# A change to a kernel

A Trainium2 kernel in Tile. Each change is traced through the code before it is run; then its result is given, and at the end why.

## The inputs

From the reference program:

~~~python
D_MODEL = 1024
BATCH = 1
SEQ = 1024
DEPTH = 2
DEC_BATCH = 8
DEC_SEQ = 8
PAST_LEN = 1024
PAGE_SIZE = 128
CONV_DIM = D_MODEL // 2
CONV_WIDTH = 31
SB_HEADS = 8
SB_HEAD_DIM = 64
SB_DIM = SB_HEADS * SB_HEAD_DIM
SB_BIAS_INIT = -6.0
Q_BLOCK = 128
SC_DIM = D_MODEL // 2
SC_WIDTH = 3
POOL_DIM = D_MODEL // 2
POOL_WINDOWS = (2, 4, 8, 16)
POOL_GROUP = POOL_DIM // len(POOL_WINDOWS)
POOL_MAX = max(POOL_WINDOWS)
FFN_DIM = ((-(-8 * D_MODEL // 3) + 255) // 256) * 256
N_EVEN = (DEPTH + 1) // 2
N_ODD = DEPTH // 2
EPS = 1e-6
kernel_name = "hybrid_conformer_stickbreak_shortconv_pool_decode_step"
~~~

The reference program's inputs, by name, type and shape:

~~~text
x_prompt: float32 [1, 1024, 1024]
x_sample: float32 [8, 8, 1024]
cache_k: float32 [1, 80, 128, 8, 64]
cache_v: float32 [1, 80, 128, 8, 64]
state_conformer: float32 [1, 8, 30, 512]
state_shortconv: float32 [1, 8, 2, 512]
state_pool: float32 [1, 8, 15, 512]
page_table: int32 [8, 8]
norm_mix_g: float32 [2, 1024]
norm_ffn_g: float32 [2, 1024]
norm_final_g: float32 [1024]
w_in_even: float32 [1, 1024, 2560]
conv_a_w: float32 [1, 31, 512]
conv_a_b: float32 [1, 512]
ln_a_g: float32 [1, 512]
ln_a_b: float32 [1, 512]
sb_bias: float32 [1, 8]
w_out_even: float32 [1, 1024, 1024]
w_in_odd: float32 [1, 1024, 2048]
conv_c_w: float32 [1, 3, 512]
pool_w: float32 [1, 4, 128, 128]
pool_scale: float32 [1, 512]
w_out_odd: float32 [1, 1024, 1024]
w_ffn_in: float32 [2, 1024, 5632]
w_ffn_out: float32 [2, 2816, 1024]
~~~

## The kernel

This version passes the check below. Parts that the changes do not touch are left out, as marked.

~~~python
from contextlib import ExitStack
import concourse.bass as bass
import concourse.tile as tile
from concourse import mybir
from concourse._compat import with_exitstack
from concourse.masks import make_identity
F = mybir.dt.float32
FR = mybir.dt.float32r
I32 = mybir.dt.int32
AF = mybir.ActivationFunctionType
OP = mybir.AluOpType
PSUM = bass.MemoryType.PSUM
DRAM = bass.MemoryType.DRAM
D = 1024
SEQ = 1024
NS = 64
T = SEQ + NS
KC = D // 128
FFN = 2816
NF = FFN // 128
CW = 31
EPS = 1e-6
EXT = CW - 1 + SEQ
SCW = 8 + CW - 1
def f32(ap):
    return ap.bitcast(F)
class Grp:
    def __init__(self, c0, c1, w):
        self.c0, self.c1, self.n, self.w = c0, c1, c1 - c0, w
        self.blocks = [(a, min(a + w, c1 - c0)) for a in range(0, c1 - c0, w)]
        self.t0, self.t1 = c0 // 128, -(-c1 // 128)
        self.cs = slice(c0, c1)
HALF = 512
GA = Grp(0, HALF, 512)
GB = Grp(HALF, T, 288)
GT = Grp(0, T, 364)
def parts(g, acc, *flat):
    k = sum(b - a == g.w for a, b in g.blocks)
    yield (acc[:, 0:k, :g.w],) + tuple(f[:, 0:k * g.w].rearrange("p (b n) -> p b n", b=k) for f in flat)
    if k < len(g.blocks):
        yield (acc[:, k, :g.n - k * g.w],) + tuple(f[:, k * g.w:g.n] for f in flat)
@with_exitstack
def trunk_kernel(ctx, tc, x_prompt, x_sample, cache_k, cache_v, state_conformer, state_shortconv, state_pool,
                 page_table, norm_mix_g, norm_ffn_g, norm_final_g, w_in_even, conv_a_w, conv_a_b, ln_a_g, ln_a_b,
                 sb_bias, w_out_even, w_in_odd, conv_c_w, pool_w, pool_scale, w_out_odd, w_ffn_in, w_ffn_out,
                 y_p, y_s, k_p, v_p, k_s, v_s, conv_p, conv_s, sc_p, sc_s, pool_p, pool_s):
    nc = tc.nc
    pe, act, dve, pool, sp = nc.tensor, nc.scalar, nc.vector, nc.gpsimd, nc.sync
    consts = ctx.enter_context(tc.tile_pool(name="consts", bufs=1))
    wpool = ctx.enter_context(tc.tile_pool(name="wpool", bufs=3))
    hpool = ctx.enter_context(tc.tile_pool(name="hpool", bufs=1))
    dram = ctx.enter_context(tc.tile_pool(name="dram", bufs=1, space=DRAM))
    ctx.enter_context(tc.manual_schedule())
    gstack = ExitStack()
    tmpbox = [gstack.enter_context(tc.tile_pool(name="tmpg", bufs=4, side="right")), 640]
    def tmp():
        return tmpbox[0].tile([128, tmpbox[1]], F, name="tmp")
    ident = consts.tile([128, 128], F, name="ident")
    make_identity(nc, ident)
    ones = consts.tile([128, 128], F, name="ones")
    dve.memset(ones, 1.0)
    eps = consts.tile([128, 1], F, name="eps")
    dve.memset(eps, EPS)
    par = consts.tile([128, 200], F, name="par")
    CONVW, MIXG, FFNG, FING, CONVB, LNG, LNB, SCWT, PSC = 0, 124, 140, 156, 164, 168, 172, 176, 188
    ss = consts.tile([128, 1152], F, name="ss")
    pool.memset(ss, 0.0)
    rr = consts.tile([128, T], F, name="rr")
    rstd = consts.tile([128, 9], F, name="rstd")
    nw = consts.tile([128, 2, 9], F, name="nw")
    hb = hpool.tile([128, KC, T], F, name="hb")
    park = dram.tile([128, KC, T], F, name="park")
    def pc(c):
        return par[:, c:c + 1]
    seq = []
    def add_in(w, c0):
        seq.append((w.rearrange("(k p) n -> p k n", p=128)[:, :, c0:c0 + 128], 8))
    def add_out(w, g, o):
        seq.append((w.rearrange("(k p) n -> p k n", p=128)[:, 2 * g:2 * g + 2, o * 512:o * 512 + 512], 2))
    def add_ffn(l):
        for g in range(NF // 2 + 1):
            if g < NF // 2:
                for f in (2 * g, 2 * g + 1):
                    add_in(w_ffn_in[l], f * 128)
                    add_in(w_ffn_in[l], FFN + f * 128)
            if g:
                for o in range(2):
                    add_out(w_ffn_out[l], g - 1, o)
    EVEN = [(j, c) for c in range(4) for j in (0, 1, 2, 3)] + [(4, c) for c in range(4)]
    for _ in range(2):
        for j, c in EVEN:
            add_in(w_in_even[0], 512 * j + c * 128)
    for _ in range(2):
        for n in range(8):
            add_in(w_out_even[0], n * 128)
        add_ffn(0)
    ODD = [(j, c) for c in range(4) for j in (3, 1, 2, 0)]
    for j, c in ODD:
        add_in(w_in_odd[0], j * 512 + c * 128)
    for n in range(8):
        add_in(w_out_odd[0], n * 128)
    add_ffn(1)
    stage, hls = {}, {}
    nxt = [0, 0]
    def w_load(upto):
        while nxt[0] < min(upto, len(seq)):
            i = nxt[0]
            src, kt = seq[i]
            stage[i] = wpool.tile([128, 1024], F, name="stage", bufs=3)
            sp.dma_start(stage[i].rearrange("p (k n) -> p k n", k=kt), src)
            nxt[0] += 1
    def w_split(upto):
        while nxt[1] < min(upto, len(seq)):
            i = nxt[1]
            w_load(i + 1)
            st = stage.pop(i)
            hl = wpool.tile([128, 2, 1024], FR, name="hl", bufs=3)
            act.activation(hl[:, 0], st, AF.Copy)
            for c in (slice(0, 512), slice(512, 1024)):
                pool.tensor_tensor(hl[:, 1, c], st[:, c], f32(hl[:, 0, c]), op=OP.subtract)
            hls[i] = hl.rearrange("p s (k n) -> p s k n", k=seq[i][1])
            nxt[1] += 1
    wj = [0]
    def w_next(live=0):
        j = wj[0]
        wj[0] += 1
        w_split(j + 3 - live)
        w_load(j + 6 - live)
        return hls.pop(j)
    def mm3(g, acc, wh, wl, x, first, last):
        for s, (w, xi) in enumerate(((wh, 0), (wh, 1), (wl, 0))):
            for b, (c0, c1) in enumerate(g.blocks):
                pe.matmul(acc[:, b, :c1 - c0], w, x[:, xi, c0:c1],
                          start=first and s == 0, stop=last and s == 2)
    def split(dst, src, g=None):
        if g is None:
            act.activation(dst[:, 0], src, AF.Copy)
            dve.tensor_tensor(dst[:, 1], src, f32(dst[:, 0]), op=OP.subtract)
        else:
            act.activation(dst[:, 0], src, AF.Copy, scale=g)
            dve.scalar_tensor_tensor(dst[:, 1], src, g, f32(dst[:, 0]), op0=OP.mult, op1=OP.subtract)
    def add_squares(g, src, first):
        if first:
            act.activation(ss[:, g.cs], src, AF.Square)
            return
        t = tmp()
        act.activation(t[:, :g.n], src, AF.Square)
        pool.tensor_tensor(ss[:, g.cs], ss[:, g.cs], t[:, :g.n], op=OP.add)
    def norm_cols(ps, count, t0, t1):
        m = ps()
        c = slice(t0, t1)
        for t in range(t0, t1):
            pe.matmul(m[:, t:t + 1], ss[:, t * 128:t * 128 + 128], ones[:, 0:1], start=True, stop=True)
        r = rstd[:, c]
        act.activation(r, m[:, c], AF.Sqrt, bias=eps, scale=1.0 / count)
        dve.tensor_scalar(nw[:, 0, c], m[:, c], 1.0 / count, EPS, op0=OP.mult, op1=OP.add)
        dve.reciprocal(r, r)
        dve.tensor_tensor(nw[:, 1, c], r, r, op=OP.mult)
        dve.tensor_tensor(nw[:, 1, c], nw[:, 1, c], nw[:, 0, c], op=OP.mult)
        dve.tensor_scalar(nw[:, 1, c], nw[:, 1, c], -0.5, 1.5, op0=OP.mult, op1=OP.add)
        dve.tensor_tensor(r, r, nw[:, 1, c], op=OP.mult)
    def norm_a(g, ps, count):
        norm_cols(ps, count, g.t0, g.t1)
        k = g.t1 - g.t0
        dg = tmp()
        dve.tensor_tensor(dg[:, :k * 128].rearrange("p (t n) -> p t n", t=k),
                          ident[:, None, :].to_broadcast([128, k, 128]),
                          rstd[:, g.t0:g.t1, None].to_broadcast([128, k, 128]), op=OP.mult)
        return dg
    def spread(g, ps, src, scale):
        for c0 in range(0, g.n, 512):
            c1 = min(c0 + 512, g.n)
            m = ps()
            pe.matmul(m[:, :c1 - c0], ones, src[:, c0:c1], start=True, stop=True)
            act.activation(rr[:, g.c0 + c0:g.c0 + c1], m[:, :c1 - c0], AF.Copy, scale=scale)
    def norm_b(g, ps, dg):
        spread(g, ps, dg, 1.0)
    def scaled(g, dst, acc):
        for a, d, r in parts(g, acc, dst, rr[:, g.cs]):
            dve.tensor_tensor(d, a, r, op=OP.mult)
    def added(g, dst, acc):
        for a, d in parts(g, acc, dst):
            dve.tensor_tensor(d, a, d, op=OP.add)
    post = []
    late = []
    def flush():
        todo, low_parts = post[:], late[:]
        post.clear()
        late.clear()
        for f in todo + low_parts:
            f()
    K0 = list(range(KC))
    def block(g, a, h, x, ks=K0, mid=None, slot=None):
        for i, k in enumerate(ks):
            if i == 4 and mid:
                mid()
            if slot and i in (2, 4, 6):
                slot()
            mm3(g, a, h[:, 0, k], h[:, 1, k], x[k], k == ks[0], k == ks[-1])
    def pair(g, accs, x, ks, hooks, slot=None):
        st = ((accs(), w_next()), (accs(), w_next(1)))
        for i, k in enumerate(ks):
            for a, h in st:
                mm3(g, a, h[:, 0, k], h[:, 1, k], x[k], k == ks[0], k == ks[-1])
            for f in hooks.get(k, []):
                f()
            if slot and i < KC - 1:
                slot()
        return st[0][0], st[1][0]
    flow = []
    def bg():
        while flow:
            try:
                next(flow[0])
                return
            except StopIteration:
                flow.pop(0)
    def drain():
        while flow:
            for piece in flow[0]:
                assert piece is not None
            flow.pop(0)
    def run_in(g, accs, x, evacs, hooks, ks=K0, tail=(lambda: None,) * 2):
        a0, a1 = pair(g, accs, x, K0, hooks)
        evacs[0](a0)
        evacs[1](a1)
        for i, e in enumerate(evacs[2:]):
            h = w_next()
            a = accs()
            end = i == len(evacs) - 3
            block(g, a, h, x, ks if end else K0, flush)
            if end:
                tail[0]()
            e(a)
            if end:
                tail[1]()
        flush()
    lowq = []
    def low(n=0):
        while len(lowq) > n:
            lowq.pop(0)()
    def prep(g, x, n, gain, squares=False):
        o, i = x[n][:, :, :g.n], hb[:, n, g.cs]
        act.activation(o[:, 0], i, AF.Copy, scale=gain)
        if squares:
            add_squares(g, i, n == 0)
        lowq.append(lambda: dve.scalar_tensor_tensor(o[:, 1], i, gain, f32(o[:, 0]), op0=OP.mult, op1=OP.subtract))
    def mix_operand(g, x, ks):
        for c in ks:
            split(x[c][:, :, :g.n], hb[:, c, g.cs])
            sp.dma_start(hb[:, c, g.cs], park[:, c, g.cs])
    def run_out(g, accs, x, gcol, ks=K0, slot=lambda: None):
        def fin(n, a):
            added(g, hb[:, n, g.cs], a)
            add_squares(g, hb[:, n, g.cs], n == 0)
        a0, a1 = pair(g, accs, x, ks, {}, slot)
        fin(0, a0)
        fin(1, a1)
        for n in range(2, 6):
            slot()
            h = w_next()
            a = accs()
            block(g, a, h, x, ks, slot=slot)
            fin(n, a)
        slot()
        a0, a1 = pair(g, accs, x, K0, {k: [lambda k=k: prep(g, x, k, pc(gcol + k)), lambda: low(0)]
                                       for k in range(6)}, slot)
        w_split(wj[0] + 3)
        for n, a in ((6, a0), (7, a1)):
            fin(n, a)
            prep(g, x, n, pc(gcol + n))
            low(1)
        low()
    def norm_hooks(g, ps, count=D, at=(4, 6)):
        box = {}
        def fa():
            box["d"] = norm_a(g, ps, count)
        return {at[0]: [fa], at[1]: [lambda: norm_b(g, ps, box["d"])]}
    def out_block(g, a, h, i, hh):
        for k in range(2):
            mm3(g, a, h[:, 0, k, i * 128:i * 128 + 128], h[:, 1, k, i * 128:i * 128 + 128], hh[:, k], k == 0, k == 1)
    def run_ffn(g, accs, ps, hidp, x, last, sig=False, slot=lambda: None):
        G = NF // 2
        n = g.n
        hid = {}
        gate = {}
        def ev_g(a):
            t = tmp()
            scaled(g, t[:, :n], a)
            if sig:
                s = tmp()
                act.activation(s[:, :n], t[:, :n], AF.Sigmoid)
                pool.tensor_tensor(t[:, :n], t[:, :n], s[:, :n], op=OP.mult)
            else:
                act.activation(t[:, :n], t[:, :n], AF.Silu)
            gate["t"] = t
        def ev_u(f, a):
            if f // 2 not in hid:
                hid[f // 2] = hidp.tile([128, 2, 2, n], FR, name="hid")
            dst = hid[f // 2][:, f % 2]
            t = tmp()
            scaled(g, t[:, :n], a)
            u = gate.pop("t")
            def fin():
                pool.tensor_tensor(t[:, :n], t[:, :n], u[:, :n], op=OP.mult)
                act.activation(dst[:, 0], t[:, :n], AF.Copy)
                late.append(lambda: dve.tensor_tensor(dst[:, 1], t[:, :n], f32(dst[:, 0]), op=OP.subtract))
            post.append(fin)
        def one(f, which):
            h = w_next()
            a = accs()
            block(g, a, h, x, slot=slot)
            flush()
            ev_g(a) if which == 0 else ev_u(f, a)
            slot()
        for q in range(G + 1):
            if q < G:
                for f in (2 * q, 2 * q + 1):
                    if f == 0:
                        run_in(g, accs, x, [ev_g, lambda a: ev_u(0, a)], norm_hooks(g, ps))
                        slot()
                        continue
                    one(f, 0)
                    one(f, 1)
            if q == G:
                flush()
                flush()
                last(hid.pop(q - 1))
            elif q:
                hh = hid.pop(q - 1)
                for o in range(2):
                    h = w_next()
                    for i in range(4):
                        a = accs()
                        out_block(g, a, h, i, hh)
                        added(g, hb[:, o * 4 + i, g.cs], a)
                        if o == 0 and i == 1:
                            flush()
                        slot()
    pt = consts.tile([1, 64], I32, name="pt")
    def page_to(t, src, j):
        r = sp.value_load(pt[0:1, j:j + 1], min_val=0, max_val=cache_k.shape[1] - 1)
        sp.dma_start(t, src[0, bass.ds(r, 1)].rearrange("o t h d -> (o t) (h d)"))
    brow = consts.tile([128, 2], F, name="brow")
    bh = consts.tile([128, 2, 8], F, name="bh")
    late8 = consts.tile([128, 8], F, name="late8")
    early = consts.tile([128, 8], F, name="early")
    sel = consts.tile([128, 64], F, name="sel")
    halo = consts.tile([128, 4, CW - 1], F, name="halo")
    ip = consts.tile([128, 8], I32, name="ip")
    ij = consts.tile([128, 8], I32, name="ij")
# ... lines 352 to 367 left out
    x1p = x1stack.enter_context(tc.tile_pool(name="x1b", bufs=1, side="right"))
    x1 = [x1p.tile([128, 2, GB.n], FR, name=f"x1_{c}") for c in range(KC)]
    astack = ExitStack()
    x1ap = astack.enter_context(tc.tile_pool(name="x1a", bufs=1, side="right"))
    x1a = [x1ap.tile([128, 2, GA.n], FR, name=f"x1a_{c}") for c in range(KC)]
    pstack = ExitStack()
    mp = pstack.enter_context(tc.tile_pool(name="mp", bufs=2, space=PSUM))
    accstack = ExitStack()
    accbox = {}
    def acc_pool(g, bufs):
        accstack.close()
        accbox["p"] = accstack.enter_context(tc.tile_pool(name=f"acc{g.c0}_{g.n}", bufs=bufs, space=PSUM))
        accbox["g"] = g
    def accs():
        return accbox["p"].tile([128, len(accbox["g"].blocks), 512], F, name="acc")
    def ms():
        return mp.tile([128, 512], F, name="m")
    acc_pool(GA, 3)
    kstack = ExitStack()
    kp_ = kstack.enter_context(tc.tile_pool(name="kpool", bufs=1))
    kall = kp_.tile([128, 4, T], F, name="kall")
# ... lines 389 to 391 left out
    st = ststack.enter_context(tc.tile_pool(name="start", bufs=1, side="right"))
    pr1 = st.tile([128, 128], F, name="pr1")
    pr2 = st.tile([128, 128], F, name="pr2")
# ... lines 395 to 397 left out
    def load_x(hf, t):
        c = slice(hf * 512, hf * 512 + 512)
        xt[hf, t] = st.tile([128, D // 2], F, name="xt", bufs=10)
        if t < 8:
            sp.dma_start(xt[hf, t], x_prompt[0, t * 128:t * 128 + 128, c])
        else:
            sp.dma_start(xt[hf, t][:64], x_sample.rearrange("b q c -> (b q) c")[:, c])
# ... lines 405 to 408 left out
    for src, c0, n in ((norm_ffn_g.rearrange("l (c p) -> (l c) p", p=128), FFNG, 16),
                       (norm_final_g.rearrange("(c p) -> c p", p=128), FING, 8),
                       (conv_a_b.rearrange("l (c p) -> (l c) p", p=128), CONVB, 4),
                       (ln_a_g.rearrange("l (c p) -> (l c) p", p=128), LNG, 4),
                       (ln_a_b.rearrange("l (c p) -> (l c) p", p=128), LNB, 4),
                       (conv_c_w[0].rearrange("j (c p) -> (j c) p", p=128), SCWT, 12),
# ... lines 415 to 420 left out
    def rest():
        m = ms()
        pe.transpose(m[:, 0:124], pr1[:124], ident[:124, :124])
        pe.transpose(m[:, 124:192], pr2[:68], ident[:68, :68])
        dve.tensor_copy(par[:, 0:MIXG], m[:, 0:MIXG])
        dve.tensor_copy(par[:, FFNG:192], m[:, FFNG:192])
# ... lines 427 to 458 left out
    def tok(ap):
        return ap.rearrange("p (b q) -> p b q", b=8)
    glu_done = set()
    held = {}
    rowp = {}
    def rescaled(g, t, a):
        if a is None:
            dve.tensor_tensor(t[:, :g.n], t[:, :g.n], rr[:, g.cs], op=OP.mult)
        else:
            scaled(g, t[:, :g.n], a)
    def ev_av(g, c):
        def f(a, t=None):
            held["v"] = tmp() if t is None else t
            rescaled(g, held["v"], a)
        return f
    def ev_ag(g, c):
        def f(a, s=None):
            t, s = held.pop("v"), tmp() if s is None else s
            rescaled(g, s, a)
# ... lines 478 to 495 left out
        return f
    def rows_out(g, src, dst_p, dst_s, hp):
        kt = tmp().rearrange("p (t c) -> p t c", t=5)
        m = ms()
# ... lines 500 to 510 left out
    def ev_q(g, hp):
        return lambda a: scaled(g, qall[:, hp, g.cs], a)
    def ev_k(g, hp):
        def f(a):
            scaled(g, kall[:, hp, g.cs], a)
            post.append(lambda: rows_out(g, kall[:, hp, g.cs], k_p, k_s, hp))
        return f
    def ev_v(g, hp):
        def f(a):
            t = tmp()
            scaled(g, t[:, :g.n], a)
            post.append(lambda: rows_out(g, t, v_p, v_s, hp))
        return f
    OFF = 5
    def conv_a(ep, cp):
        g, last = GA, []
        for c in range(4):
# ... lines 528 to 530 left out
            ext = ep.tile([128, CW - 1 + HALF], F, name="ext")
            a2 = ep.tile([128, HALF], F, name="a2", bufs=2)
            acc = cp.tile([128, 512], F, name="cacc", bufs=2)
            pool.memset(ext[:, 0:CW - 1], 0.0)
            act.activation(ext[:, CW - 1:], a, AF.Copy)
            def otap(j):
                t = a2 if j == 0 else ep.tile([128, HALF], F, name="tapb", bufs=2)
                act.activation(t, ext[:, j:j + HALF], AF.Copy, scale=pc(CONVW + j * 4 + c))
                if j:
                    pool.tensor_tensor(a2, a2, t, op=OP.add)
# ... lines 541 to 557 left out
    def conv_b(ep, cp):
        stc = {}
        def load_state(c):
            stc[c] = ep.tile([128, 2, 128], F, name="stc", bufs=2)
            for i in range(2):
                sp.dma_start(stc[c][:120, i], state_conformer[0, 4 * i:4 * i + 4, :, c * 128:c * 128 + 128]
                             .rearrange("b r c -> (b r) c"))
        load_state(0)
        for c in range(4):
            assert (GB.c0, c) in glu_done
            a, s = aall[:, c, HALF:SEQ], tok(aall[:, c, SEQ:T])
            ext = ep.tile([128, CW - 1 + HALF + 8 * SCW], F, name="ext")
            es = ext[:, CW - 1 + HALF:].rearrange("p (b r) -> p b r", b=8)
            acc = cp.tile([128, 512], F, name="cacc")
# ... lines 572 to 575 left out
            def tap(o, i, j):
                w = pc(CONVW + j * 4 + c)
                if j == 0:
                    dve.tensor_scalar(o, i, w, pc(CONVB + c), op0=OP.mult, op1=OP.add)
                else:
                    dve.scalar_tensor_tensor(o, i, w, o, op0=OP.mult, op1=OP.add)
            LATE = 6
# ... lines 583 to 604 left out
        n, cs = g.n, g.cs
        for i in range(3):
            pool.tensor_tensor(ss[:, cs], ss[:, cs] if i else aall[:, 0, cs], aall[:, i + 1, cs], op=OP.add)
        for _ in range(4):
# ... lines 609 to 619 left out
        for _ in range(3):
# ... lines 621 to 638 left out
    def attention(g):
        i0, i1 = g.t0, g.t0 + 4
        NKEY = 128 * i1
        units = [(h, i) for h in range(8) for i in range(i1 - 1, i0 - 1, -1)]
        with ExitStack() as es_:
            pa = es_.enter_context(tc.tile_pool(name=f"pa{g.c0}", bufs=1))
            zp = es_.enter_context(tc.tile_pool(name=f"zp{g.c0}", bufs=1, space=PSUM, side="right"))
            op_ = es_.enter_context(tc.tile_pool(name=f"op{g.c0}", bufs=1, space=PSUM, side="right"))
            qz = [pa.tile([128, HALF], FR, name=f"qz{i}") for i in range(2)]
# ... lines 648 to 650 left out
            def operands(h):
                hp, hh = divmod(h, 2)
                r, o = slice(hh * 64, hh * 64 + 64), slice(64 - hh * 64, 128 - hh * 64)
                k = kt_[h] = pa.tile([128, NKEY], FR, name="kt", bufs=2)
                q = qa[h] = pa.tile([128, HALF], FR, name="qa", bufs=2)
# ... lines 656 to 663 left out
            def load_v(h):
                vrow[h] = pa.tile([128, i1, 64], F, name="vrow", bufs=2)
                sp.dma_start(vrow[h], v_p[0, 0].rearrange("(t p) h d -> p t h d", p=128)[:, 0:i1, h])
            bt, qt, wt = {}, {}, {}
            def s1(u):
# ... lines 669 to 673 left out
                z = zp.tile([128, 1 if g is GA else 2, 512], F, name="z2")
# ... lines 675 to 678 left out
                q = qt[u] = pa.tile([128, NKEY], F, name="q2", bufs=2)
                be = bt[u] = pa.tile([128, NKEY], F, name="be", bufs=2)
# ... lines 681 to 684 left out
            def s2(u):
                n = 128 * (units[u][1] + 1)
                be, q = bt[u], qt.pop(u)
                e = q[:, n - 128:n][:, ::-1]
                dve.tensor_tensor_scan(e, e, ident[:, ::-1], 0.0, op0=OP.mult, op1=OP.max)
                if n > 128:
                    e = q[:, 0:n - 128][:, ::-1]
                    dve.tensor_tensor_scan(e, e, ones[:, 0:1].to_broadcast([128, n - 128]), q[:, n - 128:n - 127],
                                           op0=OP.mult, op1=OP.mult)
                dve.tensor_tensor(be[:, 0:n - 1], be[:, 0:n - 1], q[:, 1:n], op=OP.mult)
            def s3(u):
                i = units[u][1]
                be = bt.pop(u)
                w = wt[u] = pa.tile([128, i1, 128], F, name="wt")
                for j0 in range(0, i + 1, 4):
                    n = min(4, i + 1 - j0)
                    m = ms().rearrange("p (j n) -> p j n", j=4)
                    for j in range(n):
                        pe.transpose(m[:, j], be[:, (j0 + j) * 128:(j0 + j) * 128 + 128], ident)
                    act.activation(w[:, j0:j0 + n], m[:, :n], AF.Copy)
            def s4(u):
                h, i = units[u]
                hp, hh = divmod(h, 2)
                w = wt.pop(u)
                o = op_.tile([64, 128], F, name="o2")
                for j in range(i + 1):
                    pe.matmul(o, vrow[h][:, j], w[:, j], start=j == 0, stop=j == i)
                act.activation(qall[hh * 64:hh * 64 + 64, hp, i * 128:i * 128 + 128], o, AF.Copy)
# ... lines 713 to 738 left out
    def sample():
        units = [(bp, kb, b2) for bp in range(4) for kb in range(3) for b2 in range(2)]
        kpages = [(2 * bp + b2) * 8 + 3 * kb + i for bp, kb, b2 in units for i in range((3, 3, 2)[kb])]
        NK = 1032
        NB = (384, 384, 264)
        with ExitStack() as es_:
            sa = es_.enter_context(tc.tile_pool(name="sa", bufs=1))
            zp = es_.enter_context(tc.tile_pool(name="zps", bufs=1, space=PSUM, side="right"))
            op_ = es_.enter_context(tc.tile_pool(name="ops", bufs=1, space=PSUM, side="right"))
            kst = {}
            KP = 6
            def load_k(upto):
                while len(kst) < min(upto, 64):
                    j = kpages[len(kst)]
                    kst[j] = sa.tile([128, 512], F, name="kst", bufs=KP)
                    page_to(kst[j], cache_k, j)
            qb = sa.tile([128, 2, 576], FR, name="qb")
            pool.memset(f32(qb), 0.0)
            vnew = sa.tile([128, 512], F, name="vnew")
            pool.memset(vnew[64:128], 0.0)
            sp.dma_start(vnew[0:64], v_s.rearrange("a b q h d -> (a b q) (h d)"))
            def fill_q(bp):
                t = qb.rearrange("p b (h x) -> p b h x", h=4)
                for hh in range(2):
                    r = slice(hh * 64, hh * 64 + 64)
                    i = qall[r, :, SEQ + 16 * bp:SEQ + 16 * bp + 16].rearrange("p h (b q) -> p b h q", b=2)
                    o = [t[r, :, :, 64 * s + 8 * hh:64 * s + 8 * hh + 8] for s in range(2)]
                    act.activation(o[0], i, AF.Copy)
                    dve.tensor_tensor(o[1], i, f32(o[0]), op=OP.subtract)
            vst, nv = {}, [0]
            def load_v(upto):
                while nv[0] < min(upto, 32):
                    i = nv[0]
                    nv[0] += 1
                    vst[i] = sa.tile([128, 2, 512], F, name="vst", bufs=2)
                    for k in range(2):
                        page_to(vst[i][:, k], cache_v, 2 * i + k)
            z, zs, bet, qf, kth = {}, {}, {}, {}, {}
            def trans(u, pr, i):
# ... lines 778 to 780 left out
                if i == 0:
                    load_k(kpages.index(j) + n)
                    kth[u, pr] = sa.tile([128, 2, 2, 384], FR, name="kth", bufs=2)
# ... lines 784 to 799 left out
            def score(u, pr):
                bp, kb, b2 = units[u]
                if pr == 0:
                    z[u] = zp.tile([128, 512], F, name="z")
                t = kth.pop((u, pr))
                n = NB[kb]
                for i in range(2):
                    hp = 2 * pr + i
                    q = qb[:, b2, hp * 128:hp * 128 + 128]
                    for s in range(2):
                        pe.matmul(z[u][:, :n], q, t[:, s, i, :n], start=hp == 0 and s == 0, stop=hp == 3 and s == 1)
            def score_b(u):
# ... lines 812 to 814 left out
                if b2 == 0:
                    zs[bp] = sa.tile([128, 384], F, name="zs")
# ... lines 817 to 819 left out
                if b2 == 1:
                    if kb == 0:
                        bet[bp] = sa.tile([128, NK], F, name="bet")
                        qf[bp] = sa.tile([128, NK], F, name="qf")
# ... lines 824 to 827 left out
            def weights(bp):
                b, q = bet[bp], qf[bp]
                new = q[:, 1024:NK][:, ::-1]
                dve.tensor_tensor(b[:, 1024:], b[:, 1024:], early, op=OP.mult)
                dve.tensor_tensor_scan(new, new, late8[:, ::-1], 1.0, op0=OP.mult, op1=OP.max)
                for c, i in ((slice(512, 1024), q[:, 1024:1025]), (slice(0, 512), q[:, 512:513])):
                    past = q[:, c][:, ::-1]
                    dve.tensor_tensor_scan(past, past, ones[:, 0:1].to_broadcast([128, 512]), i, op0=OP.mult,
                                           op1=OP.mult)
                    yield
            def weights_b(bp):
                b, q = bet[bp], qf.pop(bp)
                dve.tensor_tensor(b[:, 0:NK - 1], b[:, 0:NK - 1], q[:, 1:NK], op=OP.mult)
                wx[bp] = sa.tile([128, 128], F, name="wx")
                dve.memset(wx[bp], 0.0)
                for b2 in range(2):
                    c = 8 * (2 * bp + b2)
                    act.activation(wx[bp][64 * b2:64 * b2 + 64, c:c + 8], b[64 * b2:64 * b2 + 64, 1024:], AF.Copy)
            def weights_t(bp):
                b = bet.pop(bp)
                t = wts[bp] = sa.tile([128, 9, 128], F, name="wts")
                for c0, n in ((0, 4), (4, 4), (8, 1)):
                    m = ms()
                    for c in range(n):
                        src = b[:, (c0 + c) * 128:(c0 + c) * 128 + 128] if c0 < 8 else wx.pop(bp)
                        pe.transpose(m[:, c * 128:c * 128 + 128], src, ident)
                    act.activation(t[:, c0:c0 + n], m[:, :n * 128].rearrange("p (c r) -> p c r", r=128), AF.Copy)
            fins = []
            vpages = [(bp, b2, k) for bp in range(4) for b2 in range(2) for k in range(8)]
            def pv(i):
                bp, b2, k = vpages[i]
                if k == 0:
                    osum[bp] = op_.tile([64, 512], F, name="o")
# ... lines 861 to 871 left out
                def fin():
                    m = ms()
                    b = 2 * bp + b2
                    for hp in range(4):
                        pe.matmul(m[:, hp * 16:hp * 16 + 16], ob[:, hp * 128:hp * 128 + 128],
                                  sel[:64, hp * 16:hp * 16 + 16], start=True, stop=True)
                    mv = m[:, 0:64].rearrange("p (h r) -> p h r", h=4)
                    for hh in range(2):
                        act.activation(qall[hh * 64:hh * 64 + 64, :, SEQ + 8 * b:SEQ + 8 * b + 8],
                                       mv[hh * 64:hh * 64 + 64, :, hh * 8:hh * 8 + 8], AF.Copy)
# ... lines 882 to 894 left out
            while s < len(steps) or chain or pvq or fins:
# ... lines 896 to 927 left out
                yield 2
    def in_proj(g, x, first, slot):
        evs = [(ev_av, ev_ag, ev_q, ev_k, ev_v)[j](g, c) for j, c in EVEN]
        for i in range(first, len(evs)):
# ... lines 932 to 952 left out
    def flow_ab():
        while "start" not in phase:
            yield None
        with tc.tile_pool(name="conv", bufs=1) as ep, \
                tc.tile_pool(name="cacc", bufs=1, space=PSUM, side="right") as cp:
            yield from conv_a(ep, cp)
        yield from conv_norm(GA)
        while "B" not in phase:
            yield None
        yield from attention(GA)
    flow.append(flow_ab())
    turn = [0]
    def slot_a():
        t, turn[0] = turn[0] - 6, turn[0] + 1
        if 0 <= t < 2 * KC and t % 2 == 0:
            feed(GB, x1, t // 2)
        if t == 2 * KC + 3:
            phase["d"] = norm_a(GB, ms, D)
        if t == 2 * KC + 6:
            norm_b(GB, ms, phase.pop("d"))
            ststack.close()
            phase["start"] = True
        bg()
# ... lines 976 to 981 left out
    rowp["crow"] = rstack.enter_context(tc.tile_pool(name="crowp", bufs=1, side="right")).tile(
# ... lines 983 to 988 left out
    hidp = hstack.enter_context(tc.tile_pool(name="hid0", bufs=2, side="right"))
    knew = consts.tile([128, 4, NS], F, name="knew")
    act.activation(knew, kall[:, :, SEQ:T], AF.Copy)
    def flow_c():
        yield from attention(GB)
        kstack.close()
        with tc.tile_pool(name="convb", bufs=1) as ep, \
                tc.tile_pool(name="caccb", bufs=1, space=PSUM, side="right") as cp:
            conv, attn = conv_b(ep, cp), sample()
            some, wait = True, False
            while some:
                some = False
                piece = next(attn, 0)
                if piece != 1:
                    wait = not wait
                    if wait or not piece:
                        some = next(conv, 0) != 0
                some = some or piece != 0
                yield 1
        yield from conv_norm(GB)
    flow.append(flow_c())
    mix_operand(GA, x1, K0)
    run_out(GA, accs, x1, FFNG, slot=bg)
    def last_a(hh):
        drain()
        for o in range(2):
            h = w_next()
            for i in range(4):
                n = o * 4 + i
                a = accs()
                out_block(GA, a, h, i, hh)
                mix_operand(GB, x1, [n])
                added(GA, hb[:, n, GA.cs], a)
                sp.dma_start(park[:, n, GA.cs], hb[:, n, GA.cs])
    run_ffn(GA, accs, ms, hidp, x1, last_a, sig=True, slot=bg)
    hstack.close()
    acc_pool(GB, 3)
    run_out(GB, accs, x1, FFNG)
    tstack, r1stack = ExitStack(), ExitStack()
    sq = list(range(KC))
    def slot_d():
        turn[0] += 1
        if sq and turn[0] % 4 == 0:
            n = sq.pop(0)
            add_squares(GA, hb[:, n, GA.cs], n == 0)
    def to_mixer(hh):
        nonlocal x1
        assert not sq
        x1stack.close()
        gstack.close()
        tmpbox[:] = [tstack.enter_context(tc.tile_pool(name="tmps", bufs=3, side="right")), 1152]
        r1p = r1stack.enter_context(tc.tile_pool(name="r1", bufs=1, side="right"))
        x1 = [r1p.tile([128, 2, T], FR, name=f"x1t_{c}") for c in range(KC)]
        for o in range(2):
            h = w_next()
            for i in range(4):
                n = o * 4 + i
                a = accs()
                out_block(GB, a, h, i, hh)
                added(GB, hb[:, n, GB.cs], a)
                sp.dma_start(park[:, n, GB.cs], hb[:, n, GB.cs])
                add_squares(GB, hb[:, n, GB.cs], n == 0)
                prep(GT, x1, n, pc(MIXG + 8 + n))
                low(1)
        low()
    with tc.tile_pool(name="hid0b", bufs=2) as hidp:
        run_ffn(GB, accs, ms, hidp, x1, to_mixer, slot=slot_d)
    acc_pool(GT, 2)
    UX = 15 + SEQ
    with tc.tile_pool(name="mx", bufs=1) as mx:
        st2 = mx.tile([128, 2, 512], F, name="st2")
# ... lines 1060 to 1062 left out
        pws = mx.tile([128, 4, 128], F, name="pws")
        sp.dma_start(pws, pool_w[0].rearrange("g c d -> c g d"))
        pwp = mx.tile([128, 2, 4, 128], FR, name="pwp")
        split(pwp, pws)
        rcnt = mx.tile([128, 16], F, name="rcnt")
        pool.iota(rcnt, pattern=[[1, 16]], base=1, channel_multiplier=0, allow_small_or_imprecise_dtypes=True)
        dve.reciprocal(rcnt, rcnt)
        rowc = mx.tile([128, 512], F, name="rowc")
        rowu = mx.tile([128, 512], F, name="rowu")
        cur = {}
        def ev_gb(c):
            def f(a):
                t = tmp()
                scaled(GT, t[:, :T], a)
                dve.tensor_tensor(hb[:, c], hb[:, c], t[:, :T], op=OP.mult)
            return f
        def ev_gc(c):
            def f(a):
                cur["gc"] = tmp()
                scaled(GT, cur["gc"][:, :T], a)
            return f
        def ev_xv(c):
            def f(a):
# ... lines 1086 to 1088 left out
                def f2():
                    pool.tensor_tensor(g[:, :T], g[:, :T], t[:, :T], op=OP.mult)
                    ext = mx.tile([128, 2 + SEQ + 80], F, name="ext1")
# ... lines 1092 to 1115 left out
        def ev_u(c):
            def f(a):
                t = tmp()
                scaled(GT, t[:, :T], a)
                def f2():
                    ux = mx.tile([128, UX + 8 * 23], F, name="ux")
                    us = ux[:, UX:].rearrange("p (b r) -> p b r", b=8)
                    pool.memset(ux[:, 0:15], 0.0)
                    act.activation(ux[:, 15:UX], t[:, 0:SEQ], AF.Copy)
                    act.activation(us[:, :, 15:], tok(t[:, SEQ:T]), AF.Copy)
                    m = ms()
                    pe.transpose(m[:, 0:120], st2[:120, 1, c * 128:c * 128 + 128], ident[:120, :120])
                    act.activation(us[:, :, 0:15], m[:, 0:120].rearrange("p (b r) -> p b r", b=8), AF.Copy)
                    m = ms()
                    pe.transpose(m[:79, 0:128], t[:, SEQ - 15:T], ident)
                    act.activation(rowu[:79, c * 128:c * 128 + 128], m[:79, 0:128], AF.Copy)
                    if c == 3:
                        sp.dma_start(pool_p[0, 0], rowu[0:15])
                        for b in range(8):
                            sp.dma_start(pool_s[0, b, 7:15], rowu[15 + 8 * b:15 + 8 * b + 8])
                    e = mx.tile([128, UX + 8 * 23], F, name="e")
                    n = UX + 8 * 23
                    dve.tensor_tensor(e[:, 1:n], ux[:, 1:n], ux[:, 0:n - 1], op=OP.add)
                    bufs = [e, ux]
                    lo = 1
                    for d in range(c):
                        s, o = bufs
                        sh = 2 << d
                        dve.tensor_tensor(o[:, lo + sh:n], s[:, lo + sh:n], s[:, lo:n - sh], op=OP.add)
                        lo += sh
                        bufs = [o, s]
                    s = bufs[0]
                    w = 2 << c
                    ssm = s[:, UX:].rearrange("p (b r) -> p b r", b=8)
                    pl = t
                    dve.scalar_tensor_tensor(pl[:, w:SEQ], s[:, 15 + w:UX], 1.0 / w, t[:, w:SEQ], op0=OP.mult,
                                             op1=OP.subtract)
                    dve.scalar_tensor_tensor(tok(pl[:, SEQ:T]), ssm[:, :, 15:], 1.0 / w, tok(t[:, SEQ:T]),
                                             op0=OP.mult, op1=OP.subtract)
                    dve.tensor_tensor(s[:, 15:15 + w], s[:, 15:15 + w], rcnt[:, 0:w], op=OP.mult)
                    dve.tensor_tensor(pl[:, 0:w], s[:, 15:15 + w], t[:, 0:w], op=OP.subtract)
                    pp = mx.tile([128, 2, T], FR, name="pp")
                    split(pp, pl[:, :T])
                    def f3():
                        for c0, c1 in GT.blocks:
                            m = ms()
                            for s_, (wi, xi) in enumerate(((0, 0), (0, 1), (1, 0))):
                                pe.matmul(m[:, :c1 - c0], pwp[:, wi, c], pp[:, xi, c0:c1], start=s_ == 0,
                                          stop=s_ == 2)
                            act.activation(hb[:, 4 + c, c0:c1], m[:, :c1 - c0], AF.Copy, scale=pc(PSC + c))
                    post.append(f3)
                post.append(f2)
            return f
        evs = [(ev_gb, ev_gc, ev_xv, ev_u)[j](c) for j, c in ODD]
        KS = [4, 5, 6, 7, 0, 1, 2, 3]
        run_in(GT, accs, x1, evs, norm_hooks(GT, ms), ks=KS,
               tail=(lambda: mix_operand(GT, x1, KS[:1]), lambda: mix_operand(GT, x1, KS[1:7])))
# ... lines 1173 to 1175 left out
    def to_y(hh):
        r1stack.close()
        accstack.close()
        yp = ystack.enter_context(tc.tile_pool(name="yp", bufs=1, side="right"))
        blkp = ystack.enter_context(tc.tile_pool(name="blkp", bufs=6, space=PSUM))
        y = yp.tile([128, 9, D], F, name="y")
        gall = yp.tile([128, D], F, name="gall")
        sp.dma_start(gall, bass.AP(tensor=norm_final_g.tensor, offset=norm_final_g.offset, ap=[[0, 128], [1, D]]))
        h0, h1 = w_next(), w_next(1)
        def item(q):
# ... lines 1186 to 1188 left out
            a = blkp.tile([128, 512], F, name="blk")[:, :c1 - c0]
# ... lines 1190 to 1230 left out
        LAG = 2
# ... lines 1232 to 1239 left out
    with tc.tile_pool(name="hid1", bufs=2) as hidp:
# ... lines 1241 to 1245 left out
_INS = ['x_prompt', 'x_sample', 'cache_k', 'cache_v', 'state_conformer', 'state_shortconv', 'state_pool', 'page_table',
        'norm_mix_g', 'norm_ffn_g', 'norm_final_g', 'w_in_even', 'conv_a_w', 'conv_a_b', 'ln_a_g', 'ln_a_b', 'sb_bias',
        'w_out_even', 'w_in_odd', 'conv_c_w', 'pool_w', 'pool_scale', 'w_out_odd', 'w_ffn_in', 'w_ffn_out']
_OUTS = [((1, 1024, 1024), 'float32'), ((8, 8, 1024), 'float32'),
# ... lines 1250 to 1254 left out
def kernel(**inputs):
# ... lines 1256 to 1262 left out
    for name in _INS:
        a = _np.ascontiguousarray(inputs[name])
        arrays[f"in_{name}_dram"] = a
        args.append(nc.dram_tensor(f"in_{name}_dram", a.shape, _mybir.dt.from_np(a.dtype), kind="ExternalInput").ap())
    for i, (shape, dtype) in enumerate(_OUTS):
        dt = _mybir.dt.from_np(_np.dtype(dtype))
        args.append(nc.dram_tensor(f"out_{i}_dram", shape, dt, kind="ExternalOutput").ap())
# ... lines 1270 to 1274 left out
~~~

## The check

Each version is built for the chip and then run in the instruction-level simulator with its race detector on. The run must end, and the outputs must be finite and agree with the reference within bounds. A version can fail by a data race, a semaphore race, a deadlock, NaN or inf, wrong values, a read of memory that it has not written, or a refusal by the build. The simulator fills memory that was never written with NaN and refuses most reads of bytes that still belong to an earlier tile. Tile gives a tile its slot at its first write; tiles of one tag take their slots in the order in which the code first writes them, while other ready work may be reordered; a deadlock over slots is found when the kernel is built.

## Change 1, to the kernel above

~~~diff
--- before.py
+++ after.py
@@ -72,20 +72,31 @@
     park = dram.tile([128, KC, T], F, name="park")
     def pc(c):
         return par[:, c:c + 1]
-    seq = []
+    loads, seq = [], []
+    def add_load(src, kt):
+        loads.append((src, kt))
+        return len(loads) - 1
+    def in_load(w, c0):
+        return add_load(w.rearrange("(k p) n -> p k n", p=128)[:, :, c0:c0 + 128], 8)
     def add_in(w, c0):
-        seq.append((w.rearrange("(k p) n -> p k n", p=128)[:, :, c0:c0 + 128], 8))
+        seq.append((in_load(w, c0), None, 0))
     def add_out(w, g, o):
-        seq.append((w.rearrange("(k p) n -> p k n", p=128)[:, 2 * g:2 * g + 2, o * 512:o * 512 + 512], 2))
-    def add_ffn(l):
+        seq.append((add_load(w.rearrange("(k p) n -> p k n", p=128)[:, 2 * g:2 * g + 2, o * 512:o * 512 + 512], 2),
+                    None, 0))
+    def add_ffn(l, plain=NF):
         for g in range(NF // 2 + 1):
             if g < NF // 2:
                 for f in (2 * g, 2 * g + 1):
-                    add_in(w_ffn_in[l], f * 128)
-                    add_in(w_ffn_in[l], FFN + f * 128)
+                    if f < plain:
+                        add_in(w_ffn_in[l], f * 128)
+                        add_in(w_ffn_in[l], FFN + f * 128)
+                    else:
+                        a = in_load(w_ffn_in[l], f * 128), in_load(w_ffn_in[l], FFN + f * 128)
+                        seq.extend(a + (r,) for r in range(4))
             if g:
                 for o in range(2):
                     add_out(w_ffn_out[l], g - 1, o)
+    PLAIN = 3
     EVEN = [(j, c) for c in range(4) for j in (0, 1, 2, 3)] + [(4, c) for c in range(4)]
     for _ in range(2):
         for j, c in EVEN:
@@ -93,7 +104,7 @@
     for _ in range(2):
         for n in range(8):
             add_in(w_out_even[0], n * 128)
-        add_ffn(0)
+        add_ffn(0, (NF, PLAIN)[_])
     ODD = [(j, c) for c in range(4) for j in (3, 1, 2, 0)]
     for j, c in ODD:
         add_in(w_in_odd[0], j * 512 + c * 128)
@@ -103,29 +114,54 @@
     stage, hls = {}, {}
     nxt = [0, 0]
     def w_load(upto):
-        while nxt[0] < min(upto, len(seq)):
+        while nxt[0] < min(upto, len(loads)) and nxt[0] - 4 not in stage:
             i = nxt[0]
-            src, kt = seq[i]
-            stage[i] = wpool.tile([128, 1024], F, name="stage", bufs=3)
+            src, kt = loads[i]
+            stage[i] = wpool.tile([128, 1024], F, name="stage", bufs=4)
             sp.dma_start(stage[i].rearrange("p (k n) -> p k n", k=kt), src)
             nxt[0] += 1
+    def need(upto):
+        a, b, _ = seq[min(upto, len(seq)) - 1]
+        return max(a, b or 0) + 1
+    sums = {}
     def w_split(upto):
         while nxt[1] < min(upto, len(seq)):
             i = nxt[1]
-            w_load(i + 1)
-            st = stage.pop(i)
+            w_load(need(i + 1))
+            a, b, r = seq[i]
             hl = wpool.tile([128, 2, 1024], FR, name="hl", bufs=3)
-            act.activation(hl[:, 0], st, AF.Copy)
-            for c in (slice(0, 512), slice(512, 1024)):
-                pool.tensor_tensor(hl[:, 1, c], st[:, c], f32(hl[:, 0, c]), op=OP.subtract)
-            hls[i] = hl.rearrange("p s (k n) -> p s k n", k=seq[i][1])
+            lo, hi = slice(0, 512), slice(512, 1024)
+            if b is None:
+                st = stage.pop(a)
+                act.activation(hl[:, 0], st, AF.Copy)
+                for c in (lo, hi):
+                    pool.tensor_tensor(hl[:, 1, c], st[:, c], f32(hl[:, 0, c]), op=OP.subtract)
+                hls[i] = hl.rearrange("p s (k n) -> p s k n", k=loads[a][1])
+            else:
+                sg, su = stage[a], stage[b]
+                if r == 0:
+                    sums["a"], sums["b"] = (sums["p"].tile([128, n], F, name=f"sum{n}") for n in (1024, 512))
+                    sa, sb = sums["a"], sums["b"]
+                    dve.tensor_tensor(sb[:, lo], su[:, lo], su[:, hi], op=OP.add)
+                    dve.tensor_tensor(sa[:, hi], sg[:, lo], su[:, lo], op=OP.subtract)
+                    dve.tensor_tensor(sa[:, lo], sb[:, lo], sg[:, lo], op=OP.subtract)
+                sa, sb = sums["a"], sums["b"]
+                if r == 2:
+                    dve.tensor_tensor(sa[:, hi], sg[:, hi], sa[:, lo], op=OP.subtract)
+                src = ((sa[:, lo], sa[:, hi]), (sb[:, lo], sg[:, lo]), (su[:, hi], sg[:, hi]), (sa[:, hi],))[r]
+                for c, x in zip((lo, hi), src):
+                    act.activation(hl[:, 0, c], x, AF.Copy)
+                    pool.tensor_tensor(hl[:, 1, c], x, f32(hl[:, 0, c]), op=OP.subtract)
+                if r == 3:
+                    stage.pop(a), stage.pop(b)
+                hls[i] = hl.rearrange("p s (f k n) -> p s f k n", f=2, k=4)
             nxt[1] += 1
     wj = [0]
     def w_next(live=0):
         j = wj[0]
         wj[0] += 1
         w_split(j + 3 - live)
-        w_load(j + 6 - live)
+        w_load(need(j + 6 - live))
         return hls.pop(j)
     def mm3(g, acc, wh, wl, x, first, last):
         for s, (w, xi) in enumerate(((wh, 0), (wh, 1), (wl, 0))):
@@ -279,7 +315,7 @@
     def out_block(g, a, h, i, hh):
         for k in range(2):
             mm3(g, a, h[:, 0, k, i * 128:i * 128 + 128], h[:, 1, k, i * 128:i * 128 + 128], hh[:, k], k == 0, k == 1)
-    def run_ffn(g, accs, ps, hidp, x, last, sig=False, slot=lambda: None):
+    def run_ffn(g, accs, ps, hidp, x, last, sig=False, slot=lambda: None, forms=None):
         G = NF // 2
         n = g.n
         hid = {}
@@ -295,12 +331,13 @@
                 act.activation(t[:, :n], t[:, :n], AF.Silu)
             gate["t"] = t
         def ev_u(f, a):
+            t = tmp()
+            scaled(g, t[:, :n], a)
+            gated(f, t, gate.pop("t"))
+        def gated(f, t, u):
             if f // 2 not in hid:
                 hid[f // 2] = hidp.tile([128, 2, 2, n], FR, name="hid")
             dst = hid[f // 2][:, f % 2]
-            t = tmp()
-            scaled(g, t[:, :n], a)
-            u = gate.pop("t")
             def fin():
                 pool.tensor_tensor(t[:, :n], t[:, :n], u[:, :n], op=OP.mult)
                 act.activation(dst[:, 0], t[:, :n], AF.Copy)
@@ -313,9 +350,47 @@
             flush()
             ev_g(a) if which == 0 else ev_u(f, a)
             slot()
+        def strassen(f):
+            w2 = n // 2
+            def prod(acc, h, i, b, first=True):
+                for k in range(4):
+                    xk = forms[b](k)
+                    for s, (wi, xi) in enumerate(((0, 0), (0, 1), (1, 0))):
+                        pe.matmul(acc[:, :w2], h[:, wi, i, k], xk[:, xi], start=first and k == 0 and s == 0,
+                                  stop=k == 3 and s == 2)
+            X, h = accs(), w_next()
+            prod(X[:, 0], h, 0, "t2")
+            prod(X[:, 1], h, 1, "t3")
+            flush()
+            slot()
+            Z, Y, h = accs(), accs(), w_next()
+            prod(Z[:, 0], h, 0, "t1")
+            prod(Y[:, 1], h, 1, "b11")
+            G_, U, P = tmp(), tmp(), tmp()
+            a, b = slice(0, w2), slice(w2, n)
+            act.activation(G_[:, a], Y[:, 1, :w2], AF.Copy)
+            h = w_next()
+            prod(Y[:, 0], h, 0, "t4")
+            dve.tensor_tensor(U[:, a], X[:, 0, :w2], G_[:, a], op=OP.add)
+            dve.tensor_tensor(U[:, b], X[:, 1, :w2], U[:, a], op=OP.add)
+            dve.tensor_tensor(P[:, b], Z[:, 0, :w2], U[:, b], op=OP.add)
+            prod(Y[:, 1], h, 1, "b21", False)
+            h = w_next()
+            prod(Z[:, 0], h, 0, "b22", False)
+            dve.tensor_tensor(P[:, a], Y[:, 0, :w2], U[:, b], op=OP.add)
+            act.activation(G_[:, a], Y[:, 1, :w2], AF.Silu)
+            dve.tensor_tensor(G_[:, b], Z[:, 0, :w2], U[:, a], op=OP.add)
+            act.activation(G_[:, b], G_[:, b], AF.Silu)
+            gated(f, P, G_)
+            slot()
         for q in range(G + 1):
             if q < G:
                 for f in (2 * q, 2 * q + 1):
+                    if forms and f >= PLAIN:
+                        if f == PLAIN:
+                            forms["switch"]()
+                        strassen(f)
+                        continue
                     if f == 0:
                         run_in(g, accs, x, [ev_g, lambda a: ev_u(0, a)], norm_hooks(g, ps))
                         slot()
@@ -1033,7 +1108,8 @@
             add_squares(GA, hb[:, n, GA.cs], n == 0)
     def to_mixer(hh):
         nonlocal x1
-        assert not sq
+        assert not sq and not jobs
+        fstack.close()
         x1stack.close()
         gstack.close()
         tmpbox[:] = [tstack.enter_context(tc.tile_pool(name="tmps", bufs=3, side="right")), 1152]
@@ -1051,8 +1127,60 @@
                 prep(GT, x1, n, pc(MIXG + 8 + n))
                 low(1)
         low()
+    def make_forms(g, fp, gcol):
+        w2 = g.n // 2
+        n1, n2 = slice(g.c0, g.c0 + w2), slice(g.c0 + w2, g.c1)
+        l, r = slice(0, w2), slice(w2, g.n)
+        xs = [fp.tile([128, 3 * w2], F, name=f"xs{k}") for k in range(4)]
+        tt = [[fp.tile([128, 2, g.n], FR, name=f"tt{k}_{i}") for i in range(2)] for k in range(4)]
+        jobs = []
+        def normed(out, c, cs):
+            dve.scalar_tensor_tensor(out, hb[:, c, cs], pc(gcol + c), rr[:, cs], op0=OP.mult, op1=OP.mult)
+        def job(k):
+            box = {}
+            def j1():
+                box["b12"] = tmp()
+                normed(xs[k][:, 0:g.n], k + 4, g.cs)
+                normed(xs[k][:, g.n:], k, n1)
+                normed(box["b12"][:, :w2], k, n2)
+            def j2():
+                b12 = box["b12"][:, :w2]
+                b21, b22, b11 = xs[k][:, l], xs[k][:, r], xs[k][:, g.n:]
+                t = box["t"] = tmp(), tmp()
+                dve.tensor_tensor(t[0][:, l], b12, b11, op=OP.subtract)
+                dve.tensor_tensor(t[1][:, l], b22, b12, op=OP.subtract)
+                dve.tensor_tensor(t[0][:, r], b22, t[0][:, l], op=OP.subtract)
+                dve.tensor_tensor(t[1][:, r], b21, t[0][:, r], op=OP.subtract)
+            def j3():
+                for i, t in enumerate(box["t"]):
+                    act.activation(tt[k][i][:, 0], t[:, :g.n], AF.Copy)
+                    pool.tensor_tensor(tt[k][i][:, 1], t[:, :g.n], f32(tt[k][i][:, 0]), op=OP.subtract)
+            return [j1, j2, j3]
+        for k in range(4):
+            jobs += job(k)
+        def switch():
+            while jobs:
+                jobs.pop(0)()
+            for k in range(4):
+                split(x1[4 + k][:, :, l], xs[k][:, g.n:])
+            for k in range(4):
+                split(x1[k][:, :, :g.n], xs[k][:, 0:g.n])
+        forms = {"b21": lambda k: x1[k][:, :, l], "b22": lambda k: x1[k][:, :, r], "b11": lambda k: x1[4 + k][:, :, l],
+                 "switch": switch}
+        for i, (a, b) in enumerate((("t1", "t2"), ("t3", "t4"))):
+            forms[a] = lambda k, i=i: tt[k][i][:, :, l]
+            forms[b] = lambda k, i=i: tt[k][i][:, :, r]
+        return forms, jobs
     with tc.tile_pool(name="hid0b", bufs=2) as hidp:
-        run_ffn(GB, accs, ms, hidp, x1, to_mixer, slot=slot_d)
+        fstack = ExitStack()
+        fp = sums["p"] = fstack.enter_context(tc.tile_pool(name="forms", bufs=1))
+        forms, jobs = make_forms(GB, fp, FFNG)
+        def slot_f():
+            if not jobs or wj[0] < jstart:
+                return slot_d()
+            jobs.pop(0)()
+        jstart = wj[0] + 3
+        run_ffn(GB, accs, ms, hidp, x1, to_mixer, slot=slot_f, forms=forms)
     acc_pool(GT, 2)
     UX = 15 + SEQ
     with tc.tile_pool(name="mx", bufs=1) as mx:
~~~

### Trace

1. Hunks in order.
   - `loads`/`seq`: load and split indices separate; `add_ffn(0, (NF, PLAIN)[_])` makes f = 3..21 of the second pass four entries each.
   - `w_load`/`need`/`w_split`/`w_next`: stage bufs go 3 to 4 with a guard; `sum1024` and `sum512` tiles are added; the split is done by halves.
   - `run_ffn`: `gated` is factored out, and `strassen` uses three acc tiles, three tmp tiles and four hl tiles.
   - `to_mixer`: closes `fstack` and asserts that `jobs` is empty.
   - `make_forms`: four xs tiles, eight tt tiles, twelve jobs that use tag `tmp`, and `switch`, which rewrites x1.
   - `slot_f`: runs jobs once `wj[0] >= jstart`.

2. Load indices. A pair holds loads a and b = a+1 until r = 3. `w_load(need(i + 1))` needs b; its guard tests b-4, which an earlier in-order split popped. The guard `nxt[0] - 4 not in stage` holds load a+4 until `stage.pop(a)`. Every overwritten stage slot has all of its readers written first. This closes.

3. hl slots (3). At entry j, `w_split(j + 3)` creates hl j+2 in the slot of j-1. In `strassen`, both prods of one h precede the next `w_next()`, so j-1 has no later reader. This closes.

4. Algebra. With A11 = sg lo, A12 = sg hi, A21 = su lo, A22 = su hi, the code forms S1 = sb lo, S2 = sa lo, S3 = old sa hi and S4 = `sg[:, hi] - sa[:, lo]`. Forms: t1 = b12-b11, t3 = b22-b12, t2 = b22-t1, t4 = b21-t2. X0 = S2·t2, X1 = S3·t3, Z0 = S1·t1, Y1 = A11·b11, Y0 = A22·t4. Gate left is Y1 + A12·b21. Up left is Y0+U3. Gate right is (Z0 + S4·b22)+U2. Up right is Z0+U3. All four are the Winograd results, with t4's sign matching the addition.

5. Accumulation flags. Acc is [128, 2, 512], one bank per half, w2 = 288. On the chip `prod(Y[:, 1], h, 1, "b21", False)` adds to P1; between them only Y[:, 0], another bank, is started. The same holds for Z[:, 0], with only the banks of Y started in between. The Trainium skill's PSUM page says `first_mm` clears only the output's own bank and that hardware allows a partial sum to be read in mid-group when synchronised, so the reads of P1 and P5 are legal on the chip. Each DVE instruction has one PSUM input. Banks: 3 x 2 + 2 = 8.

6. Do the jobs read rr and hb correctly? The pair inside `run_in` runs `norm_b` at k = 6, before wj reaches W+3. hb of GB is first changed by the out blocks of q = 1, after f = 3's `switch` empties the jobs. `switch` reads only xs, so the overwrite of x1 takes nothing that is still wanted.

7. Do the square slots still empty `sq`? The jobs take 12 slot calls. Strassen gives 19 x 2 = 38 and the out blocks q = 1..10 give 80, against about 32 needed. `assert not sq and not jobs` closes this.

8. Space while forms is open. xs: 4 x 3456 = 13,824. tt: 8 x 4608 = 36,864. sums: 4096+2048 = 6144. Together 56,832. Visible others: stage 16,384, hl 24,576, hb 34,816, tmp 10,240, x1 36,864, hid 18,432, and visible consts 13,216 with small tiles padded to 32 bytes. The visible sum is 211,360 against about 208 KiB. Pools in left-out lines may also be open, so the total cannot be formed. It stays a risk, not a finding.

9. Tag `tmp` in the plain part: `tmpg` has `bufs=4`. Can jobs and evacuations hold more than four? Let W be wj at the call of `run_ffn`.
   - `run_in` takes two weights (W+2). `ev_g` makes G0 and `ev_u(0)` makes U0. Its final `flush()` writes fin0, whose late part is held because `low_parts` was copied first. U0 stays live. The following `slot()` sees W+2 < W+3 and runs `slot_d`.
   - `one(1, 0)`: wj = W+3. Slots at i = 2, 4, 6 run j1(0), j2(0), j3(0). At j2(0) the live tiles are U0, b12, t0, t1: exactly four. The `flush()` writes late0, G1 is made, and the trailing `slot()` runs j1(1).
   - `one(1, 1)`: at i = 2, j2(1) has G1, b12, t0, t1: four. At i = 4, j3(1) frees t0 and t1. At i = 6, j1(2) makes a new b12. `flush()` finds nothing. `ev_u(1)` makes U1, and `gated` appends fin1 to `post`.
   - The trailing `slot()` then runs j2(2). G1, U1 and b12 are live. `t[0][:, l]` takes the fourth slot. `dve.tensor_tensor(t[1][:, l], b22, b12, op=OP.subtract)` is the first write of a fifth tile.

10. Can any of the four be released before that write? b12 is read by the blocked instruction itself. t0 is read afterwards by `b22, t[0][:, l]` and by j3(2). G1 and U1 are read by fin1: `pool.tensor_tensor(t[:, :n], t[:, :n], u[:, :n], op=OP.mult)`. fin1 is written only at the `flush()` of `one(2, 0)`, after that block's slots.
   In between, slot i = 2 runs j3(2), whose ScalarE copy and Pool subtract of t[1] need the blocked tile. The Pool queue therefore has the subtract of t[1] ahead of fin1's multiply. The kernel enters `tc.manual_schedule()`, which keeps the written order. The cycle is: t[1] waits for a slot; the slot waits for fin1 on Pool; fin1 stands behind a Pool instruction that reads t[1].

11. Could fin1 be moved ahead as other ready work? Its inputs are ready, and a free reordering would release G1. That is the only escape. It goes against the manual order, and the ScalarE and Pool streams carry j3(2) first.

12. Later tmp use. Strassen f+1 holds P(f), whose late part is unwritten, plus G_, U and P: four, if the transient tile of `add_squares` returns its slot to the pool. That fits but has no spare.

13. Weighing. The algebra, banks, stage and hl slots all close. The fifth live `tmp` at j2(2) is reached on the fixed sequence of trips, and no released slot precedes it in written order. The space total is near its limit but unprovable. The forecast is a deadlock over slots found at build, with doubt resting on how strictly the manual order is kept.

Verdict before the run: it deadlocks (chance of passing: 27 in 100).

### Result

The version deadlocked.

~~~text
DeadlockException: Deadlock detected!
Tile stage_11389 (needed by I-11390, InstDMACopy from kernel.py::121) is waiting for a slot of tag 'stage' (without tag= or offset=, a tile's tag is its name) of pool 'wpool' (bufs=4); all of that tag's slots are held by stage_11040, stage_11042, stage_11277, stage_11356.
Tile tmp_11185 (needed by I-11187, InstTensorTensor from kernel.py::1151) is waiting for a slot of tag 'tmp' (without tag= or offset=, a tile's tag is its name) of pool 'tmpg' (bufs=4); all of that tag's slots are held by tmp_11108, tmp_11166, tmp_11182, tmp_11184.
If the tiles on a line above must be live at the same time, raise bufs= for their tag or give some of them another tag.
  line 1398, in kernel: with _tile.TileContext(nc) as tc:
~~~

## Why change 1 failed

Another version passed the same check. Against the failing version (the hunks that bear on the fault; one other is left out):

~~~diff
--- before.py
+++ after.py
@@ -1137,25 +1140,22 @@
         def normed(out, c, cs):
             dve.scalar_tensor_tensor(out, hb[:, c, cs], pc(gcol + c), rr[:, cs], op0=OP.mult, op1=OP.mult)
         def job(k):
-            box = {}
+            b21, b22, b11 = xs[k][:, l], xs[k][:, r], xs[k][:, g.n:]
             def j1():
-                box["b12"] = tmp()
                 normed(xs[k][:, 0:g.n], k + 4, g.cs)
-                normed(xs[k][:, g.n:], k, n1)
-                normed(box["b12"][:, :w2], k, n2)
+                normed(b11, k, n1)
             def j2():
-                b12 = box["b12"][:, :w2]
-                b21, b22, b11 = xs[k][:, l], xs[k][:, r], xs[k][:, g.n:]
-                t = box["t"] = tmp(), tmp()
-                dve.tensor_tensor(t[0][:, l], b12, b11, op=OP.subtract)
-                dve.tensor_tensor(t[1][:, l], b22, b12, op=OP.subtract)
-                dve.tensor_tensor(t[0][:, r], b22, t[0][:, l], op=OP.subtract)
-                dve.tensor_tensor(t[1][:, r], b21, t[0][:, r], op=OP.subtract)
-            def j3():
-                for i, t in enumerate(box["t"]):
-                    act.activation(tt[k][i][:, 0], t[:, :g.n], AF.Copy)
-                    pool.tensor_tensor(tt[k][i][:, 1], t[:, :g.n], f32(tt[k][i][:, 0]), op=OP.subtract)
-            return [j1, j2, j3]
+                t, u = tmp(), tmp()
+                b12 = t[:, r]
+                normed(b12, k, n2)
+                dve.tensor_tensor(t[:, l], b12, b11, op=OP.subtract)
+                dve.tensor_tensor(u[:, l], b22, b12, op=OP.subtract)
+                dve.tensor_tensor(t[:, r], b22, t[:, l], op=OP.subtract)
+                dve.tensor_tensor(u[:, r], b21, t[:, r], op=OP.subtract)
+                for o, x in zip(tt[k], (t, u)):
+                    act.activation(o[:, 0], x[:, :g.n], AF.Copy)
+                    pool.tensor_tensor(o[:, 1], x[:, :g.n], f32(o[:, 0]), op=OP.subtract)
+            return [j1, j2]
         for k in range(4):
             jobs += job(k)
         def switch():
~~~

Tag `tmp` of pool `tmpg` has `bufs=4`, and the job split over j1, j2 and j3 needs a fifth tile. The message's kernel.py::1151 falls on `dve.tensor_tensor(t[1][:, l], b22, b12, op=OP.subtract)` when lines are counted from the hunk header. By creation order the four holders are likely G1 (tmp_11108), job 2's b12 (tmp_11166), U1 (tmp_11182) and t[0] (tmp_11184). The wanted tile t[1] is tmp_11185.

None can be released first. The blocked instruction reads b12, and t[0] is read after it. G1 and U1 wait for f = 1's `fin`, written only at the `flush()` of `one(2, 0)`. By then j3(2) has put a Pool subtract of t[1] ahead of `fin`'s Pool multiply. What decides is that all slots of the tag are held, as the message says, and that none of the holders can be released before the blocked write.

The stage line likely follows from this. stage_11040 and stage_11042 fit the pair for f = 3, whose r = 0 sums stand on VectorE behind the blocked write.

The repair puts b12 in `t[:, r]`, creates `t, u = tmp(), tmp()` and finishes with both inside j2. At the worst trailing slot G1, U1, t and u make four. That cures the overflow. One hunk of the repair is left out, so what else it changes cannot be read here.

On a chip. The build stops while the instructions are being ordered, so no program exists and nothing reaches a chip.

The trace in hindsight. The forecast was right. Steps 9 and 10 decided it: j2(2) in the trailing slot of `one(1, 1)`, with G1, U1, b12 and t[0] live, and `fin` behind j3(2) on Pool. The instruction named is the reported one. The result settles step 11's doubt: no reordering released G1. Step 8's open space doubt is eased by the passing version, whose printed lines still use the xs and tt tiles; the left-out hunk is not shown, so the sums tiles cannot be compared. The trace did not foresee the stage wait, a likely consequence through VectorE. This message says nothing of step 5's resumed accumulation groups, and the printed hunk does not touch them.

To carry over. When background jobs share a rotating tag with deferred evacuations, count the live tiles at every slot call, including the one after an evacuation whose `fin` is not yet written. Then check that at least one holder's last reader is not the instruction that waits, does not depend on it, and is not queued behind it or behind an instruction that depends on it.
